# A change to a kernel

A Trainium2 kernel in Tile for eight cores. Each change is traced through the code before it is run; then its result is given, and at the end why.

## The inputs

From the reference program:

~~~python
D_MODEL = 2048
BATCH = 1
SEQ = 256
DEPTH = 2
N_MIXERS = 2
N_A_LAYERS = (DEPTH + 1) // 2
N_B_LAYERS = DEPTH // 2
SWA_HEADS = 32
SWA_KV_HEADS = 4
SWA_HEAD_DIM = D_MODEL // SWA_HEADS
SWA_GROUP = SWA_HEADS // SWA_KV_HEADS
SWA_WINDOW = 128
SWA_BLOCK = SWA_WINDOW
SWA_QKV_COLS = (SWA_HEADS + 2 * SWA_KV_HEADS) * SWA_HEAD_DIM
DIFF_HEADS = 16
DIFF_HEAD_DIM = D_MODEL // (2 * DIFF_HEADS)
DIFF_V_DIM = 2 * DIFF_HEAD_DIM
Q_BLOCK = 128
MEM_LEN = 256
X_HEADS = 4
X_HEAD_DIM = 128
X_WIDTH = X_HEADS * X_HEAD_DIM
D_FF = 5632
CONV_WIDTH = 3
RMS_EPS = 1e-6
NEG_INF = -1e30
kernel_name = "hybrid_swa_sink_diffattn_memxattn_convffn"
_drawn_inputs = setup_float32
def setup_float32(seed: int = 0) -> dict:
    key = jax.random.key(0)
    ks = iter(jax.random.split(key, 32))
    f32 = jnp.float32
    def normal(shape, scale):
        return jax.random.normal(next(ks), shape, f32) * scale
    def gain(shape):
        return 1.0 + normal(shape, 0.02)
    out_scale = (2.0 * DEPTH) ** -0.5
    return {
        "x": normal((BATCH, SEQ, D_MODEL), 1.0),
        "mem": normal((BATCH, MEM_LEN, D_MODEL), 1.0),
        "norm_mix": gain((DEPTH, D_MODEL)),
        "norm_cross": gain((DEPTH, D_MODEL)),
        "norm_mem": gain((DEPTH, D_MODEL)),
        "norm_ffn": gain((DEPTH, D_MODEL)),
        "norm_final": gain((D_MODEL,)),
        "swa_w_qkv": normal((N_A_LAYERS, D_MODEL, SWA_QKV_COLS), D_MODEL ** -0.5),
        "swa_w_o": normal((N_A_LAYERS, SWA_HEADS * SWA_HEAD_DIM, D_MODEL), (SWA_HEADS * SWA_HEAD_DIM) ** -0.5 * out_scale),
        "swa_sinks": normal((N_A_LAYERS, SWA_HEADS), 0.5),
        "diff_w_qkv": normal((N_B_LAYERS, D_MODEL, 3 * D_MODEL), D_MODEL ** -0.5),
        "diff_w_o": normal((N_B_LAYERS, DIFF_HEADS * DIFF_V_DIM, D_MODEL), (DIFF_HEADS * DIFF_V_DIM) ** -0.5 * out_scale),
        "diff_lambda_q1": normal((N_B_LAYERS, DIFF_HEAD_DIM), 0.1),
        "diff_lambda_k1": normal((N_B_LAYERS, DIFF_HEAD_DIM), 0.1),
        "diff_lambda_q2": normal((N_B_LAYERS, DIFF_HEAD_DIM), 0.1),
        "diff_lambda_k2": normal((N_B_LAYERS, DIFF_HEAD_DIM), 0.1),
        "diff_subln": gain((N_B_LAYERS, DIFF_V_DIM)),
        "x_w_q": normal((DEPTH, D_MODEL, X_WIDTH), D_MODEL ** -0.5),
        "x_w_kv": normal((DEPTH, D_MODEL, 2 * X_WIDTH), D_MODEL ** -0.5),
        "x_w_o": normal((DEPTH, X_WIDTH, D_MODEL), X_WIDTH ** -0.5 * out_scale),
        "ffn_w_up": normal((DEPTH, D_MODEL, 2 * D_FF), D_MODEL ** -0.5),
        "ffn_conv_w": normal((DEPTH, CONV_WIDTH, 2 * D_FF), CONV_WIDTH ** -0.5),
        "ffn_conv_b": normal((DEPTH, 2 * D_FF), 0.02),
        "ffn_w_down": normal((DEPTH, D_FF, D_MODEL), D_FF ** -0.5 * out_scale),
    }
def setup_float32(seed=0):
    import zlib
    import numpy as np
    out = dict(_drawn_inputs(seed))
    spreads = {}
    factors = {'norm_mix': 4.917,
     'norm_cross': 8.0,
     'norm_mem': 8.0,
     'norm_ffn': 4.617,
     'norm_final': 2.787,
     'swa_sinks': 3.119,
     'diff_lambda_q2': 8.0,
     'diff_subln': 8.0,
     'ffn_conv_b': 4.715}
    for name, (base, spread) in spreads.items():
        noise = np.random.default_rng([zlib.crc32(name.encode()), seed]).standard_normal(out[name].shape)
        drawn = base * np.exp(spread * noise) if base else spread * noise
        out[name] = __import__('jax').numpy.asarray(drawn.astype(out[name].dtype))
    for name, factor in factors.items():
        out[name] = (out[name] * factor).astype(out[name].dtype)
    return out
def setup_inputs():
    return {k: jnp.asarray(v).astype(jnp.bfloat16) for k, v in setup_float32(0).items()}
~~~

## The kernel

This version passes the check below.

~~~python
import math
import numpy as np
import concourse.bass as bass
from concourse import mybir
BF = mybir.dt.bfloat16
F32 = mybir.dt.float32
F16 = mybir.dt.float16
ALU = mybir.AluOpType
ACT = mybir.ActivationFunctionType
AX = mybir.AxisListType
RING = 24
DEPTH = 2
DEP = mybir.DependencyInfo(mybir.DependencyClass.Sync, mybir.DependencyReason.DATA)
SHARED_SLOT = {'hni0': 'oT', 'hni1': 'vT', 'o32': 'hg', 'qT0': 'qT', 'oT0': 'oT', 'mine': 'hnc', 'y': 'hnc', 'kvT': 'vT', 'cP': 'P', 'cPT': 'PT', 'cD': 'D', 'sq': 'vT'}
GROUPS = [list(range(8))]
ALL = ("core_a", "core_b", "hbm")
EPS = 1e-6
LAMBDA_INIT = 0.8 - 0.6 * math.exp(-0.3 * 1)
def input_shard_spec():
    return {
        "swa_w_o": (None, ALL, None),
        "swa_sinks": (None, ALL),
        "diff_w_o": (None, ALL, None),
        "ffn_w_down": (None, ALL, None),
    }
def _distance_tables():
    i = np.arange(128)[:, None].astype(np.float32)
    j = np.arange(128)[None, :].astype(np.float32)
    masked = np.float32(1e30)
    cur = np.where(i >= j, i - j, masked)
    swa_prev = np.where(j > i, i - j + 128, masked)
    full_prev = i - j + 128
    return np.concatenate([swa_prev, cur, full_prev], axis=1).astype(np.float32)
def _slope_table():
    t = np.zeros((8, 8), np.float32)
    for r in range(8):
        for k in range(4):
            t[r, k] = -(2.0 ** (-8.0 * (4 * r + k + 1) / 32))
        for k in range(2):
            t[r, 4 + k] = -(2.0 ** (-8.0 * (2 * r + k + 1) / 16))
    return t
def kernel(tc, ins, outs):
    nc = tc.nc
    from contextlib import ExitStack
    with ExitStack() as es:
        _body(tc, nc, ins, outs[0], es)
CHAIN, SIDE, QKV, DOWN, UP = range(5)
class _Plan:
    def __init__(self, tc):
        self.tc = tc
        self.pe_ns = 0.0
        self.events = set()
    def run(self, stages):
        live = [[g, CHAIN, 0.0, None] for g in stages]
        clock = 0.0
        while live:
            able = [x for x in live if x[3] is None or x[3] in self.events]
            now = [x for x in able if x[2] <= clock]
            if not now:
                clock = min(x[2] for x in able)
                continue
            x = min(now, key=lambda x: x[1])
            self.pe_ns = 0.0
            try:
                if x[1] == CHAIN:
                    with self.tc.high_priority():
                        r = next(x[0])
                else:
                    r = next(x[0])
            except StopIteration:
                live.remove(x)
                clock += self.pe_ns
                continue
            clock += self.pe_ns
            if isinstance(r, str):
                x[3] = r
            else:
                x[1], x[2], x[3] = r[0], clock + r[1], None
class _Tensor:
    def __init__(self, engine, plan):
        self.engine, self.plan = engine, plan
    def matmul(self, out, lhsT, rhs, **kw):
        n = 1
        for d in rhs.shape[1:]:
            n *= d
        self.plan.pe_ns += max(27.0, n * (2.05 if rhs.dtype == F32 else 0.513))
        return self.engine.matmul(out, lhsT, rhs, **kw)
def _body(tc, nc, ins, out, es):
    V, S, G = nc.vector, nc.scalar, nc.gpsimd
    plan = _Plan(tc)
    T = _Tensor(nc.tensor, plan)
    const = es.enter_context(tc.sbuf_pool(name="const", bufs=1))
    wp = es.enter_context(tc.sbuf_pool(name="wp", bufs=1))
    wk = es.enter_context(tc.sbuf_pool(name="wk", bufs=2))
    pp = es.enter_context(tc.psum_pool(name="pp", bufs=8))
    def ctile(shape, dt, name):
        return const.tile(shape, dt, name=name)
    def wt(shape, dt, name, X):
        tag = SHARED_SLOT.get(name, name)
        return wk.tile(shape, dt, name=f"{name}{X}", tag=f"{tag}{X}", bufs=1)
    def psum(tag):
        return pp.tile([128, 512], F32, name=tag, tag=tag, bufs={"p0": 2, "p1": 2, "pf": 4}[tag])
    S.preload_act_table_set("natural_log_exp_and_others")
    pid = nc.sync.partition_id()
    pidg = nc.gpsimd.partition_id()
    recent = []
    def ring(shape, dt, name):
        return wp.tile(shape, dt, name=name, tag="w", bufs=RING)
    def load(dst, src):
        d = nc.sync.dma_start(out=dst, in_=src)
        if len(recent) >= DEPTH:
            tc.add_manual_dep(d.ins, recent[-DEPTH].ins.name, DEP, reason="bound the bytes queued ahead of an exchange")
        recent.append(d)
    def wload(src):
        t = ring([128, src.shape[0] // 128, src.shape[1]], BF, "w")
        load(t[:], src.rearrange("(a p) n -> p a n", p=128))
        return t
    def wload2(src):
        return [wload(src[1024 * n:1024 * n + 1024, :]) for n in range(2)]
    xs = ring([32, 2048], BF, "xsh")
    for X in range(2):
        nc.sync.dma_start(out=xs[16 * X:16 * X + 16, :], in_=ins["x"][0, bass.ds(pid * 16 + X * 128, 16), :])
    kz0 = ctile([128, 2, 256], F32, "kz0")
    kz1 = ctile([128, 2, 2, 256], F16, "kz1")
    qz = [[ctile([128, 4, 128], (F32, F16)[l], f"qz{l}{X}") for X in range(2)] for l in range(2)]
    act5 = [ctile([128, 128], F16, f"act5_{X}") for X in range(2)]
    for t in (kz0, kz1, *qz[0], *qz[1], *act5):
        G.memset(t[:], 0.0)
    dist_d = nc.inline_tensor(_distance_tables(), name="dist_tab")
    slope_d = nc.inline_tensor(_slope_table(), name="slope_tab")
    ident_d = nc.inline_tensor(np.eye(128, dtype=np.float32), name="ident_tab")
    identf = ctile([128, 128], F32, "identf")
    S.dma_start(out=identf[:], in_=ident_d[:, :])
    g_nat = ctile([128, 128], BF, "g_nat")
    for n, key in enumerate(("norm_mix", "norm_cross", "norm_mem", "norm_ffn")):
        S.dma_start(out=g_nat[32 * n:32 * n + 32, :], in_=ins[key][:, :].rearrange("l (a p) -> (l a) p", p=128))
    gf_nat = ctile([16, 128], BF, "gf_nat")
    S.dma_start(out=gf_nat[:], in_=ins["norm_final"][:].rearrange("(a p) -> a p", p=128))
    ident = ctile([128, 128], BF, "ident")
    V.tensor_copy(ident[:], identf[:])
    ones_d = ctile([128, 128], F32, "ones_d")
    V.memset(ones_d[:], 1.0 / 2048)
    ones_v = ctile([128, 128], BF, "ones_v")
    V.memset(ones_v[:], 1.0 / 128)
    eps = ctile([128, 1], F32, "eps")
    V.memset(eps[:], EPS)
    gT = ctile([128, 9, 16], F32, "gT")
    ps = psum("pf")
    T.matmul(ps[:, 0:128], g_nat[:], ident[:], start=True, stop=True)
    V.tensor_copy(gT[:, 0:8].rearrange("p n a -> p (n a)"), ps[:, 0:128])
    G_MIX, G_CROSS, G_MEM, G_FFN, G_FIN = 0, 2, 4, 6, 8
    wq_src = ins["swa_w_qkv"][0]
    hp = pid // 2
    mt = ring([128, 2048], BF, "mt")
    load(mt[:], ins["mem"][0, bass.ds((pid % 2) * 128, 128), :])
    w_q0 = wload2(wq_src[:, bass.ds(pid * 256, 256)])
    w_kv0 = ring([128, 16, 128], BF, "w")
    load(w_kv0[:, :, 0:64], wq_src[:, bass.ds(hp * 64 + 2048, 64)].rearrange("(a p) n -> p a n", p=128))
    load(w_kv0[:, :, 64:128], wq_src[:, bass.ds(hp * 64 + 2304, 64)].rearrange("(a p) n -> p a n", p=128))
    hn0 = [[ring([128, 8, 256], F16, f"hn0_{X}{n}") for n in range(2)] for X in range(2)]
    for t in (*hn0[0], *hn0[1]):
        G.memset(t[:, 0, 0:1], 0.0)
    memT = [ring([128, 16, 128], F16, "memT") for n in range(3)]
    a2a_lo = [ring([128, 8, 256], F16, f"a2a_lo{X}") for X in range(2)]
    for t in (*memT, *a2a_lo):
        G.memset(t[:, 0, 0:1], 0.0)
    dist = ctile([128, 384], F32, "dist")
    slope = ctile([128, 8], F32, "slope")
    sinkb16 = ctile([128, 4], BF, "sinkb16")
    sinkb = ctile([128, 4], F32, "sinkb")
    bm0 = ctile([128, 4, 256], F32, "bm0")
    bm1 = bm0
    lq = ctile([128, 4, 64], BF, "lq")
    gsub16 = ctile([128, 1], BF, "gsub16")
    gsub = ctile([128, 1], F32, "gsub")
    lamv = ctile([128, 4], F32, "lamv")
    cw_nat = [ctile([44, 128], BF, f"cw_nat{l}") for l in range(2)]
    cw = ctile([128, 88], F32, "cw")
    def load_positions():
        S.dma_start(out=dist[:], in_=dist_d[:, :])
        G.dma_start(out=slope[:], in_=slope_d[bass.ds(pidg, 1), :].broadcast_to([128, 8]))
        G.dma_start(out=sinkb16[:], in_=ins["swa_sinks"][:, :].broadcast_to([128, 4]))
    def positions0():
        V.tensor_copy(sinkb[:], sinkb16[:])
        for k in range(4):
            V.tensor_scalar(bm0[:, k, :], dist[:, 0:256], slope[:, k:k + 1], None, ALU.mult)
    def load_small():
        todo = []
        def later(out, in_):
            todo.append(lambda: G.dma_start(out=out, in_=in_))
        for l in range(2):
            for kind in range(2):
                base = pidg * 704 + 5632 * kind
                later(
                    cw_nat[l][15 * kind:15 * kind + 15, :],
                    ins["ffn_conv_w"][l, :, bass.ds(base, 640)].rearrange("k (c p) -> k c p", p=128),
                )
                later(
                    cw_nat[l][30:33, 64 * kind:64 * kind + 64],
                    ins["ffn_conv_w"][l, :, bass.ds(base + 640, 64)],
                )
                later(
                    cw_nat[l][33 + 5 * kind:38 + 5 * kind, :],
                    ins["ffn_conv_b"][l, bass.ds(base, 640)].rearrange("(c p) -> c p", p=128),
                )
                later(
                    cw_nat[l][43:44, 64 * kind:64 * kind + 64],
                    ins["ffn_conv_b"][l:l + 1, bass.ds(base + 640, 64)],
                )
        for n, key in enumerate(("diff_lambda_q1", "diff_lambda_k1", "diff_lambda_q2", "diff_lambda_k2")):
            later(lq[:, n, :], ins[key][:, :].broadcast_to([128, 64]))
        later(gsub16[:], ins["diff_subln"][0, :].rearrange("(p o) -> p o", o=1))
        return todo
    ag_q = [ctile([128, 8, 256], F16, f"ag_q{X}") for X in range(2)]
    ag_f = ag_q
    a2a_hi = [ctile([128, 8, 256], F16, f"a2a_hi{X}") for X in range(2)]
    kvall = [ctile([128, 8, 192], F32, "kvall0"), ctile([128, 8, 256], F16, "kvall1")]
    kall = [kvall[0][:, :, 0:128], kvall[1][:, :, 0:128]]
    vall = [kvall[0][:].bitcast(F16)[:, :, 256:384], kvall[1][:, :, 128:256]]
    evout = [t[:].rearrange("p r f -> p (r f)").bitcast(BF) for t in ag_q]
    cc = es.enter_context(
        tc.collective(
            replica_groups=GROUPS,
            shared_outs=[t[:] for t in (*hn0[0], *hn0[1], *ag_q, *a2a_hi, *a2a_lo, *kvall)],
            sems=24,
        )
    )
    used = [0]
    def gather(dst, src, pattern="R p f -> S p R f"):
        sem = cc.sems[used[0]]
        used[0] += 1
        inc = cc.remote_dma_broadcast_einops(dst, src[:], remote_sem=sem, repeat=pattern)
        cc.wait_inc(sem, inc, acquire=[dst])
    def alltoall(dst, src):
        dst = dst[:]
        sem = cc.sems[used[0]]
        used[0] += 1
        inc = cc.remote_dma_broadcast_einops(dst, src[:], remote_sem=sem, rearrange="R p S f -> S p R f")
        cc.wait_inc(sem, inc, acquire=[dst])
    h = [ctile([128, 256], F32, f"h{X}") for X in range(2)]
    def kt(t, a):
        return t[:].rearrange("p r (a t) -> p r a t", a=16)[:, :, a, :]
    def rstd_rows(t):
        junk = wk.tile([128, 2048], BF, name="junk", tag="send")
        ms = wk.tile([128, 1], F32, name="ms", tag="ms")
        S.activation(junk[:], t[:], ACT.Square, accum_out=ms[:])
        ln = wk.tile([128, 1], F32, name="lnr", tag="lnr")
        S.activation(ln[:], ms[:], ACT.Ln, bias=eps[:], scale=1.0 / 2048)
        r = wk.tile([128, 1], F32, name="rr", tag="rr")
        S.activation(r[:], ln[:], ACT.Exp, scale=-0.5)
        return r
    def split_diag(r):
        hi = wk.tile([128, 128], BF, name="dgh", tag="dgh", bufs=1)
        V.tensor_scalar(hi[:], ident[:], r[:], None, ALU.mult)
        lo = wk.tile([128, 128], BF, name="dgl", tag="dgl", bufs=1)
        V.scalar_tensor_tensor(lo[:], ident[:], r[:], hi[:], ALU.mult, ALU.subtract)
        return hi, lo
    def transposed_scaled(t, dg, q):
        ps = psum("pf")
        for k in range(4):
            a = 4 * q + k
            for n in range(2):
                T.matmul(ps[:, 128 * k:128 * k + 128], t[:, 128 * a:128 * a + 128], dg[n][:], start=(n == 0), stop=(n == 1))
        return ps[:].rearrange("p (a t) -> p a t", a=4)
    def gained(dst_hi, dst_lo, ps, gi, q):
        g = gT[:, gi, 4 * q:4 * q + 4].unsqueeze(2).broadcast_to([128, 4, 128])
        if dst_lo is None:
            V.tensor_tensor(dst_hi[:, 4 * q:4 * q + 4, :], ps, g, ALU.mult)
            return
        t32 = wk.tile([128, 4, 128], F32, name="t32", tag="ge", bufs=1)
        V.tensor_tensor(t32[:], ps, g, ALU.mult)
        S.copy(dst_hi[:, 4 * q:4 * q + 4, :], t32[:])
        V.tensor_tensor(dst_lo[:, 4 * q:4 * q + 4, :], t32[:], dst_hi[:, 4 * q:4 * q + 4, :], ALU.subtract)
    def init_resid():
        ps = psum("p0")
        for a in range(16):
            T.matmul(ps[:, 32 * a:32 * a + 32], xs[:, 128 * a:128 * a + 128], ident[0:32, 0:32], start=True, stop=True)
        for X in range(2):
            eng = V.tensor_copy if X == 0 else S.copy
            eng(h[X][:].rearrange("p (a t) -> p a t", a=16), ps[:].rearrange("p (a x t) -> p x a t", a=16, x=2)[:, X])
    def init_half(X):
        both = [wt([128, 256], F16, f"hni{n}", X) for n in range(2)]
        hi, lo = [t[:].rearrange("p (a t) -> p a t", a=16) for t in both]
        yield from norm_local(X, G_MIX, hi, lo)
        for n in range(2):
            gather(hn0[X][n][:], both[n])
        yield QKV, 7000
    def norm_local(X, gi, dst, lo=None):
        sq = wt([128, 256], F32, "ln2", X)
        S.activation(sq[:], h[X][:], ACT.Square)
        red = wt([128, 16], F32, "red", X)
        V.tensor_reduce(red[:], sq[:].rearrange("p (a t) -> p t a", a=16), AX.X, ALU.add)
        yield CHAIN, 1000
        ps = psum(f"p{X}")
        T.matmul(ps[:, 0:16], ones_d[:], red[:], start=True, stop=True)
        hg = wt([128, 16, 16], F32, "hg", X)
        V.tensor_tensor(
            hg[:], h[X][:].rearrange("p (a t) -> p a t", a=16),
            gT[:, gi, :].unsqueeze(2).broadcast_to([128, 16, 16]), ALU.mult,
        )
        ln = wt([128, 16], F32, "lnl", X)
        S.activation(ln[:], ps[:, 0:16], ACT.Ln, bias=eps[:])
        r = wt([128, 16], F32, "rl", X)
        S.activation(r[:], ln[:], ACT.Exp, scale=-0.5)
        rb = r[:].unsqueeze(1).broadcast_to([128, 16, 16])
        if lo is None:
            V.tensor_tensor(dst, hg[:], rb, ALU.mult)
        else:
            V.tensor_tensor(hg[:], hg[:], rb, ALU.mult)
            S.copy(dst, hg[:])
            V.tensor_tensor(lo, hg[:], dst, ALU.subtract)
    def add_received(X, bufs):
        ps = psum(f"p{X}")
        n = 0
        for r in range(8):
            for buf in bufs:
                T.matmul(ps[:, 0:256], ident[:], buf[:, r, :], start=(n == 0), stop=(n == 8 * len(bufs) - 1))
                n += 1
        V.tensor_tensor(h[X][:], h[X][:], ps[:, 0:256], ALU.add)
    def project_out(X, lhs, rhs, nk, dst, alt, tag=None, split=False, cls=CHAIN):
        sends = [wk.tile([128, 8, 256], F16, name="send", tag="send") for _ in range(1 + split)]
        views = [t[:].rearrange("p s (a t) -> p a s t", a=16) for t in sends]
        for q in range(4):
            yield cls, 0
            ps = psum(tag or f"p{X}")
            for k in range(4):
                a = 4 * q + k
                for j in range(nk):
                    T.matmul(ps[:, 128 * k:128 * k + 128], lhs(j, a), rhs(j), start=(j == 0), stop=(j == nk - 1))
            d = [v[:, 4 * q:4 * q + 4] for v in views]
            src = ps[:].rearrange("p (a s t) -> p a s t", a=4, s=8)
            if split:
                S.copy(d[0], src)
                V.tensor_tensor(d[1], src, d[0], ALU.subtract)
            elif (q + alt) % 2 == 0:
                V.tensor_copy(d[0], src)
            else:
                S.copy(d[0], src)
        for buf, t in zip(dst, sends):
            alltoall(buf, t)
        yield CHAIN, 6500 if split else 4800
    v0 = ctile([128, 2, 2, 64], F16, "v0")
    v1 = ctile([128, 2, 256], F16, "v1")
    def softmax_heads(X, sc, kn, sink):
        mx = wt([128, 4], F32, "mx", X)
        V.tensor_reduce(mx[:], sc, AX.X, ALU.max)
        if sink:
            V.tensor_tensor(mx[:], mx[:], sinkb[:], ALU.max)
        nm = wt([128, 4], F32, "nm", X)
        V.tensor_scalar(nm[:], mx[:], -1.0, None, ALU.mult)
        P = wt([128, 4, kn], F16, "P", X)
        sums = wt([128, 4], F32, "sums", X)
        for k in range(4):
            S.activation(P[:, k, 0:kn], sc[:, k, :], ACT.Exp, bias=nm[:, k:k + 1], accum_out=sums[:, k:k + 1])
        if sink:
            se = wt([128, 4], F32, "se", X)
            V.tensor_tensor(se[:], sinkb[:], nm[:], ALU.add)
            S.activation(se[:], se[:], ACT.Exp)
            V.tensor_tensor(sums[:], sums[:], se[:], ALU.add)
        r = wt([128, 4], F32, "rs", X)
        V.reciprocal(r[:], sums[:])
        return P, r
    def diags(X, r):
        D = wt([128, 4, 128], F16, "D", X)
        for k in range(4):
            V.tensor_scalar(D[:, k, :], ident[:], r[:, k:k + 1], None, ALU.mult)
        return D
    def qkv0(X):
        hn = [t[:].rearrange("p r (a t) -> p a r t", a=16) for t in hn0[X]]
        ps = psum(f"p{X}")
        for j in range(3):
            for a in range(16):
                if a % 8 == 0:
                    yield QKV, 0
                for n in range(2):
                    w = w_q0[a // 8][:, a % 8, 128 * j:128 * j + 128] if j < 2 else w_kv0[:, a, :]
                    T.matmul(ps[:, 128 * j:128 * j + 128], w, hn[n][:, a], start=(a == 0 and n == 0), stop=(a == 15 and n == 1))
        qT = wt([128, 2, 128], F32, "qT0", X)
        S.mul(qT[:].rearrange("p j t -> p (j t)"), ps[:, 0:256], 0.125)
        V.tensor_copy(kz0[0:64, 0, 128 * X:128 * X + 128], ps[0:64, 256:384])
        V.tensor_copy(kz0[64:128, 1, 128 * X:128 * X + 128], ps[0:64, 256:384])
        kvT = wt([128, 128], F32, "kvT", X)
        S.copy(kvT[:], ps[:, 256:384])
        yield CHAIN, 700
        ps = psum(f"p{X}")
        T.matmul(ps[:, 0:128], kvT[:], identf[:], start=True, stop=True)
        S.copy(v0[:, X, 0, :], ps[:, 64:128])
        V.tensor_tensor(v0[:, X, 1, :], ps[:, 64:128], v0[:, X, 0, :], ALU.subtract)
        return qT
    def attn0(X, qT, wo):
        kn = 128 * (X + 1)
        lo = 128 * (1 - X)
        sc = wt([128, 4, kn], F32, "sc", X)
        for j in range(2):
            ps = psum(f"p{X}")
            for i in range(2):
                T.matmul(ps[:, kn * i:kn * i + kn], qT[:, j, :], kz0[:, i, 0:kn], start=True, stop=True)
            V.tensor_tensor(
                sc[:, 2 * j:2 * j + 2, 0:kn], ps[:, 0:2 * kn].rearrange("p (i k) -> p i k", i=2),
                bm0[:, 2 * j:2 * j + 2, lo:256], ALU.add,
            )
        P, r = softmax_heads(X, sc[:, :, 0:kn], kn, True)
        PT = wt([128, X + 1, 4, 128], F16, "PT", X)
        for b in range(X + 1):
            yield CHAIN, (3600 + 800 * X if b == 0 else 0)
            ps = psum(f"p{X}")
            for k in range(4):
                T.matmul(ps[:, 128 * k:128 * k + 128], P[:, k, 128 * b:128 * b + 128], ident[:], start=True, stop=True)
            eng = V.tensor_copy if b == 0 else S.copy
            eng(PT[:, b].rearrange("p k t -> p (k t)"), ps[:])
        yield CHAIN, 900
        ps = psum(f"p{X}")
        for k in range(4):
            for b in range(X + 1):
                for n in range(2):
                    T.matmul(ps[:, 64 * k:64 * k + 64], PT[:, b, k, :], v0[:, b, n, :], start=(b == 0 and n == 0), stop=(b == X and n == 1))
        o = wt([128, 4, 64], F32, "o32", X)
        V.tensor_tensor(o[:], ps[:, 0:256].rearrange("p (k c) -> p k c", k=4), r[:].unsqueeze(2).broadcast_to([128, 4, 64]), ALU.mult)
        yield CHAIN, 600
        ps = psum(f"p{X}")
        of = o[:].rearrange("p k c -> p (k c)")
        for j in range(2):
            T.matmul(ps[:, 128 * j:128 * j + 128], of[:, 128 * j:128 * j + 128], identf[:], start=True, stop=True)
        oT = wt([128, 4, 128], F16, "oT0", X)
        S.copy(oT[:, 0:2].rearrange("p j t -> p (j t)"), ps[:, 0:256])
        V.tensor_tensor(oT[:, 2:4].rearrange("p j t -> p (j t)"), ps[:, 0:256], oT[:, 0:2].rearrange("p j t -> p (j t)"), ALU.subtract)
        yield CHAIN, 900
        yield from project_out(X, lambda j, a: wo[j % 2][:, 0, 128 * a:128 * a + 128], lambda j: oT[:, j, :], 4, (a2a_hi[X], a2a_lo[X]), X, split=True)
    def qkv1(X, wq, wkk, wv):
        hn = ag_q[X]
        qT = wt([128, 2, 128], F16, "qT", X)
        ps = psum(f"p{X}")
        for j in range(2):
            for a in range(16):
                if a % 8 == 0:
                    yield QKV, 0
                T.matmul(ps[:, 128 * j:128 * j + 128], wq[a // 8][:, a % 8, 128 * j:128 * j + 128], kt(hn, a), start=(a == 0), stop=(a == 15))
        S.mul(qT[:].rearrange("p j t -> p (j t)"), ps[:, 0:256], 0.125)
        ps = psum(f"p{X}")
        for j in range(2):
            for a in range(16):
                if a % 8 == 0:
                    yield QKV, 0
                T.matmul(ps[:, 128 * j:128 * j + 128], wkk[a // 8][:, a % 8, 128 * j:128 * j + 128], kt(hn, a), start=(a == 0), stop=(a == 15))
        for m in range(2):
            eng = V.tensor_copy if m == 0 else S.copy
            eng(
                kz1[64 * m:64 * m + 64, :, m, 128 * X:128 * X + 128],
                ps[64 * m:64 * m + 64, 0:256].rearrange("p (j t) -> p j t", j=2),
            )
        ps = psum(f"p{X}")
        for j in range(2):
            for a in range(16):
                if a % 8 == 0:
                    yield QKV, 0
                T.matmul(ps[:, 128 * j:128 * j + 128], wv[a // 8][:, a % 8, 128 * j:128 * j + 128], kt(hn, a), start=(a == 0), stop=(a == 15))
        vT = wt([128, 256], F16, "vT", X)
        S.copy(vT[:], ps[:, 0:256])
        yield CHAIN, 500
        ps = psum(f"p{X}")
        for j in range(2):
            T.matmul(ps[:, 128 * j:128 * j + 128], vT[:, 128 * j:128 * j + 128], ident[:], start=True, stop=True)
        V.tensor_copy(v1[:, X, :], ps[:, 0:256])
        return qT
    def attn1(X, qT, wo):
        kn = 128 * (X + 1)
        lo = 128 * (1 - X)
        sc = wt([128, 4, kn], F32, "sc", X)
        for j in range(2):
            ps = psum(f"p{X}")
            for m in range(2):
                T.matmul(ps[:, kn * m:kn * m + kn], qT[:, j, :], kz1[:, j, m, 0:kn], start=True, stop=True)
            V.tensor_tensor(
                sc[:, 2 * j:2 * j + 2, 0:kn], ps[:, 0:2 * kn].rearrange("p (i k) -> p i k", i=2),
                bm1[:, j, lo:256].unsqueeze(1).broadcast_to([128, 2, kn]), ALU.add,
            )
        P, r = softmax_heads(X, sc[:, :, 0:kn], kn, False)
        V.tensor_tensor(r[:], r[:], lamv[:], ALU.mult)
        D = diags(X, r)
        AT = wt([128, X + 1, 4, 128], F16, "PT", X)
        for b in range(X + 1):
            yield CHAIN, (3600 + 800 * X if b == 0 else 0)
            ps = psum(f"p{X}")
            for j in range(2):
                for m in range(2):
                    T.matmul(ps[:, 128 * j:128 * j + 128], P[:, 2 * j + m, 128 * b:128 * b + 128], D[:, 2 * j + m, :], start=(m == 0), stop=(m == 1))
            eng = V.tensor_copy if b == 0 else S.copy
            eng(AT[:, b, 0:2].rearrange("p k t -> p (k t)"), ps[:, 0:256])
        yield CHAIN, 700
        po = psum(f"p{X}")
        for j in range(2):
            for b in range(X + 1):
                T.matmul(po[:, 128 * j:128 * j + 128], v1[:, b, 128 * j:128 * j + 128], AT[:, b, j, :], start=(b == 0), stop=(b == X))
        sq = wt([128, 256], BF, "sq", X)
        S.activation(sq[:], po[:, 0:256], ACT.Square)
        yield CHAIN, 600
        pn = psum(f"p{X}")
        T.matmul(pn[:, 0:256], ones_v[:], sq[:], start=True, stop=True)
        ln = wt([128, 256], F32, "ln2", X)
        S.activation(ln[:], pn[:, 0:256], ACT.Ln, bias=eps[:])
        S.activation(ln[:], ln[:], ACT.Exp, scale=-0.5)
        oT = wt([128, 2, 128], F16, "oT", X)
        V.scalar_tensor_tensor(oT[:].rearrange("p j t -> p (j t)"), po[:, 0:256], gsub[:], ln[:], ALU.mult, ALU.mult)
        yield CHAIN, 1500
        yield from project_out(X, lambda j, a: wo[j][:, 0, 128 * a:128 * a + 128], lambda j: oT[:, j, :], 2, (a2a_hi[X],), X)
    def mem_norm():
        dg = split_diag(rstd_rows(mt))
        for q in range(4):
            yield SIDE, 1300
            ps = transposed_scaled(mt, dg, q)
            gained(memT[0], memT[2], ps, G_MEM, q)
            gained(memT[1], None, ps, G_MEM + 1, q)
    def mem_kv(l, wkk, wv):
        parts = [memT[l], memT[2]][:2 - l]
        ps = psum("pf")
        for a in range(16):
            if a % 8 == 0:
                yield SIDE, 0
            for n, m in enumerate(parts):
                T.matmul(ps[:, 0:128], wkk[:, a, :], m[:, a, :], start=(a == 0 and n == 0), stop=(a == 15 and n == 1 - l))
        yield SIDE, 0
        for a in range(16):
            T.matmul(ps[:, 128:256], memT[l][:, a, :], wv[:, a, :], start=(a == 0), stop=(a == 15))
        if l == 0:
            kv = wk.tile([128, 192], F32, name="kvs0", tag="kvs", bufs=1)
            vd = kv[:].bitcast(F16)[:, 256:384]
        else:
            kv = wk.tile([128, 256], F16, name="kvs1", tag="kvs", bufs=1)
            vd = kv[:, 128:256]
        S.mul(kv[:, 0:128], ps[:, 0:128], 128.0 ** -0.5)
        S.copy(vd, ps[:, 128:256])
        gather(kvall[l][:], kv)
        plan.events.add(f"kv{l}")
    def cross(X, l, wq, wo):
        n = 2 - l
        if l == 0:
            add_received(X, (a2a_hi[X], a2a_lo[X]))
            plan.events.add(f"cross0{X}")
        else:
            add_received(X, (a2a_hi[X],))
        hn = wt([128, 16, 32], F16, "hnc", X)
        yield from norm_local(X, G_CROSS + l, hn[:, :, 0:16], hn[:, :, 16:32] if l == 0 else None)
        yield CHAIN, 1800 if l == 0 else 1300
        ps = psum(f"p{X}")
        for c in range(4):
            for a in range(16):
                T.matmul(ps[:, 32 * c:32 * c + 16 * n], wq[a // 4][:, a % 4, 128 * c:128 * c + 128], hn[:, a, 0:16 * n], start=(a == 0), stop=(a == 15))
        qd = qz[l][X][:].rearrange("p c n -> p (c n)")
        qd = bass.AP(tensor=qd.tensor, offset=qd.offset, ap=[qd.ap[0], [160, 4], [1, 16]])
        pq = ps[:, 0:128].rearrange("p (c t) -> p c t", c=4)
        V.tensor_copy(qd, pq[:, :, 0:16])
        if l == 0:
            V.tensor_tensor(qd, qd, pq[:, :, 16:32], ALU.add)
        yield CHAIN, 900 if l == 0 else 500
        ps = psum(f"p{X}")
        for c in range(4):
            T.matmul(ps[:, 0:256], qz[l][X][:, c, :], kall[l][:, 2 * c:2 * c + 2, :], start=(c == 0), stop=(c == 3))
        mx = wt([128, 1], F32, "cmx", X)
        V.tensor_reduce(mx[:], ps[:, 0:256], AX.X, ALU.max, negate=True)
        P = wt([128, 256], F16, "cP", X)
        sm = wt([128, 1], F32, "csm", X)
        S.activation(P[:], ps[:, 0:256], ACT.Exp, bias=mx[:], accum_out=sm[:])
        r = wt([128, 1], F32, "crs", X)
        V.reciprocal(r[:], sm[:])
        D = wt([128, 128], F16, "cD", X)
        V.tensor_scalar(D[:], ident[:], r[:], None, ALU.mult)
        yield CHAIN, 2000
        ps = psum(f"p{X}")
        for b in range(2):
            T.matmul(ps[:, 128 * b:128 * b + 128], P[:, 128 * b:128 * b + 128], D[:], start=True, stop=True)
        PT = wt([128, 2, 128], F16, "cPT", X)
        V.tensor_copy(PT[:].rearrange("p b t -> p (b t)"), ps[:, 0:256])
        yield CHAIN, 700
        ps = psum(f"p{X}")
        for c in range(4):
            for b in range(2):
                T.matmul(ps[:, 16 * c:16 * c + 16], vall[l][:, 2 * c + b, :], PT[:, b, 32 * c:32 * c + 16], start=(b == 0), stop=(b == 1))
        oT = wt([128, 4, 16], F16, "coT", X)
        S.copy(oT[:].rearrange("p c t -> p (c t)"), ps[:, 0:64])
        yield CHAIN, 400
        ps = psum(f"p{X}")
        for a in range(16):
            for c in range(4):
                T.matmul(ps[:, 16 * a:16 * a + 16], wo[c][:, 0, 128 * a:128 * a + 128], oT[:, c, :], start=(c == 0), stop=(c == 3))
        V.tensor_tensor(h[X][:], h[X][:], ps[:, 0:256], ALU.add)
        mine = wt([128, 256], F16, "mine", X)
        yield from norm_local(X, G_FFN + l, mine[:].rearrange("p (a t) -> p a t", a=16))
        gather(ag_f[X][:], mine)
        plan.events.add(f"gather{l}{X}")
        yield UP, 4500
    uu = [None, None]
    def ffn(X, l, wg, wu, wd):
        hn = ag_f[X]
        if X == 0:
            uu[l] = wk.tile([128, 11, 258], F16, name="uu", tag="uu", bufs=1)
            G.memset(uu[l][:, :, 0:2], 0.0)
        u = uu[l]
        off = 2 + 128 * X
        b0 = 44 * l
        ab = wk.tile([128, 11, 128], F16, name="ab", tag="ab")
        def wcol(kind, c):
            w = (wg, wu)[kind][c // 2]
            if kind == 1 and c == 4:
                return lambda a: w[:, a, :]
            return lambda a: w[a // 8][:, a % 8, 128 * (c % 2):128 * (c % 2) + 128]
        def conv(slot, ps_ap, w_of, bias):
            acc = wk.tile([128, 128], F32, name="acc", tag="acc", bufs=4)
            S.activation(acc[:], ps_ap, ACT.Identity, bias=cw[:, bias:bias + 1], scale=cw[:, w_of(2):w_of(2) + 1])
            V.scalar_tensor_tensor(acc[:], u[:, slot, off - 1:off + 127], cw[:, w_of(1):w_of(1) + 1], acc[:], ALU.mult, ALU.add)
            V.scalar_tensor_tensor(ab[:, slot, :], u[:, slot, off - 2:off + 126], cw[:, w_of(0):w_of(0) + 1], acc[:], ALU.mult, ALU.add)
        def gate(g, n, up, dst):
            gm = wk.tile([128, 2, 128], F16, name="gm", tag="gm")
            e = wk.tile([128, 2, 128], F32, name="ge", tag="ge", bufs=1)
            p = g.shape[0]
            gmv, ev = gm[0:p, 0:n], e[0:p, 0:n]
            V.tensor_scalar(gmv, g, -40.0, None, ALU.max)
            S.activation(ev, gmv, ACT.Exp, scale=-1.0)
            S.activation(ev, ev, ACT.Ln, bias=1.0)
            S.activation(gmv, ev, ACT.Exp, scale=-1.0)
            V.tensor_tensor(dst, g, up, ALU.mult)
            V.tensor_tensor(dst, dst, gmv, ALU.mult)
        act = wk.tile([128, 5, 128], F16, name="act", tag="act")
        for c in (5, 0, 1, 2, 3, 4):
            ps = psum("pf")
            if c < 5:
                for kind in range(2):
                    w = wcol(kind, c)
                    for a in range(16):
                        if a % 8 == 0:
                            yield UP, 0
                        T.matmul(ps[:, 128 * kind:128 * kind + 128], w(a), kt(hn, a), start=(a == 0), stop=(a == 15))
                S.copy(u[:, c:c + 6:5, off:off + 128], ps[:, 0:256].rearrange("p (k t) -> p k t", k=2))
                for kind in range(2):
                    conv(5 * kind + c, ps[:, 128 * kind:128 * kind + 128], lambda k, kind=kind: b0 + 15 * kind + 5 * k + c, b0 + 33 + 5 * kind + c)
            else:
                wmix = wmix_of(wg, wu)
                for a in range(16):
                    if a % 8 == 0:
                        yield UP, 0
                    T.matmul(ps[:, 0:128], wmix(a), kt(hn, a), start=(a == 0), stop=(a == 15))
                S.copy(u[:, 10, off:off + 128], ps[:, 0:128])
                conv(10, ps[:, 0:128], lambda k: b0 + 30 + k, b0 + 43)
            if c in (1, 3, 4):
                c0 = c & 6
                gate(ab[:, c0:c + 1, :], c + 1 - c0, ab[:, 5 + c0:6 + c, :], act[:, c0:c + 1, :])
            elif c == 5:
                up5 = wk.tile([64, 1, 128], F16, name="up5", tag="up5", bufs=1)
                S.copy(up5[:, 0, :], ab[64:128, 10, :])
                gate(ab[0:64, 10:11, :], 1, up5[:], act5[X][0:64].unsqueeze(1))
        plan.events.add(f"up{l}{X}")
        yield DOWN, 3200
        yield from project_out(
            X, lambda j, a: wd[j][:, 0, 128 * a:128 * a + 128],
            lambda j: act[:, j, :] if j < 5 else act5[X][:], 6, (a2a_hi[X],), X, "pf", cls=DOWN,
        )
    def wmix_of(wg, wu):
        w = wg[2]
        return lambda a: w[a // 8][:, a % 8, 128:256]
    def load_ffn(l):
        src = ins["ffn_w_up"][l]
        wg, wu = [], []
        last = [ring([128, 8, 256], BF, "w") for _ in range(2)]
        for n in range(2):
            rows = src[1024 * n:1024 * n + 1024, :]
            load(last[n][:, :, 0:192], rows[:, bass.ds(pid * 704 + 512, 192)].rearrange("(a p) n -> p a n", p=128))
            load(last[n][:, :, 192:256], rows[:, bass.ds(pid * 704 + 6272, 64)].rearrange("(a p) n -> p a n", p=128))
        for n in range(2):
            for kind, lst in ((0, wg), (1, wu)):
                lst.append(wload2(src[:, bass.ds(pid * 704 + 5632 * kind + 256 * n, 256)]))
        wg.append(last)
        wu.append(wload(src[:, bass.ds(pid * 704 + 6144, 128)]))
        wd = []
        for c in range(6):
            t = ring([128, 1, 2048], BF, "w")
            if c < 5:
                load(t[:, 0, :], ins["ffn_w_down"][l, 128 * c:128 * c + 128, :])
            else:
                load(t[64:128, 0, :], ins["ffn_w_down"][l, 0:64, :])
                load(t[0:64, 0, :], ins["ffn_w_down"][l, 640:704, :])
            wd.append(t)
        return wg, wu, wd
    def after_ffn(X, l):
        add_received(X, (a2a_hi[X],))
        if l == 0:
            mine = wt([128, 256], F16, "mine", X)
            yield from norm_local(X, G_MIX + 1, mine[:].rearrange("p (a t) -> p a t", a=16))
            gather(ag_q[X][:], mine)
            yield QKV, 4500
        else:
            y = wt([128, 16, 16], F16, "y", X)
            yield from norm_local(X, G_FIN, y[:])
            ys = wk.tile([16, 2048], BF, name="ys", tag="send")
            yield CHAIN, 1300
            for q in range(4):
                yield CHAIN, 0
                ps = psum(f"p{X}")
                for k in range(4):
                    T.matmul(ps[0:16, 128 * k:128 * k + 128], y[:, 4 * q + k, :], ident[:], start=True, stop=True)
                eng = V.tensor_copy if q % 2 == 0 else S.copy
                eng(ys[:, 512 * q:512 * q + 512], ps[0:16, :])
            gather(evout[X], ys, "R p f -> S (R p) f")
            nc.sync.dma_start(out=out[0, 128 * X:128 * X + 128, :], in_=evout[X])
    def load_xkv(l):
        return [wload(ins["x_w_kv"][l, :, bass.ds(hp * 128 + 512 * n, 128)]) for n in range(2)]
    def load_xq(l):
        return [wload(ins["x_w_q"][l, 512 * n:512 * n + 512, :]) for n in range(4)]
    def load_xo(l):
        return [wload(ins["x_w_o"][l, 128 * c:128 * c + 128, :]) for c in range(4)]
    load_positions()
    wkv0 = load_xkv(0)
    w_o0 = [wload(ins["swa_w_o"][0, 128 * j:128 * j + 128, :]) for j in range(2)]
    small = load_small()
    wkv1 = load_xkv(1)
    w_xq0 = load_xq(0)
    w_xo0 = load_xo(0)
    ffn0_w = load_ffn(0)
    wd_src = ins["diff_w_qkv"][0]
    w1 = [wload2(wd_src[:, bass.ds(pid * 256 + 2048 * n, 256)]) for n in range(3)]
    w_o1 = [wload(ins["diff_w_o"][0, 128 * j:128 * j + 128, :]) for j in range(2)]
    w_xq1 = load_xq(1)
    w_xo1 = load_xo(1)
    ffn1_w = load_ffn(1)
    lp = ctile([128, 2, 64], F32, "lp")
    ls = ctile([128, 2], F32, "ls")
    le = ctile([128, 2], F32, "le")
    def conv_params(l):
        ps = psum("pf")
        T.matmul(ps[:, 0:44], cw_nat[l][:], ident[0:44, 0:44], start=True, stop=True)
        T.matmul(ps[:, 128:144], gf_nat[:], ident[0:16, 0:16], start=True, stop=True)
        V.tensor_copy(cw[:, 44 * l:44 * l + 44], ps[:, 0:44])
        V.tensor_copy(gT[:, 8], ps[:, 128:144])
    def diff_params():
        for k in range(2):
            V.tensor_scalar(bm1[:, k, 0:128], dist[:, 256:384], slope[:, 4 + k:5 + k], None, ALU.mult)
            V.tensor_scalar(bm1[:, k, 128:256], dist[:, 128:256], slope[:, 4 + k:5 + k], None, ALU.mult)
        V.tensor_scalar(gsub[:], gsub16[:], 1.0 - LAMBDA_INIT, None, ALU.mult)
        for n in range(2):
            V.tensor_tensor(lp[:, n, :], lq[:, 2 * n, :], lq[:, 2 * n + 1, :], ALU.mult)
        V.tensor_reduce(ls[:], lp[:], AX.X, ALU.add)
        S.activation(le[:], ls[:], ACT.Exp)
        V.memset(lamv[:], 1.0)
        for k in (1, 3):
            V.tensor_tensor(lamv[:, k:k + 1], le[:, 1:2], le[:, 0:1], ALU.subtract)
            V.tensor_scalar(lamv[:, k:k + 1], lamv[:, k:k + 1], -LAMBDA_INIT, None, ALU.add)
    def half(X):
        done = plan.events.add
        if X == 0:
            init_resid()
        else:
            yield "init0"
        done(f"init{X}")
        yield from init_half(X)
        qT = yield from qkv0(X)
        done(f"qkv0{X}")
        yield "positions"
        if X == 1:
            yield "qkv00"
        yield from attn0(X, qT, w_o0)
        done(f"attn0{X}")
        yield "kv0"
        yield from cross(X, 0, w_xq0, w_xo0)
        yield "conv"
        if X == 1:
            yield "up00"
        yield from ffn(X, 0, *ffn0_w)
        yield from after_ffn(X, 0)
        qT = yield from qkv1(X, *w1)
        done(f"qkv1{X}")
        yield "diff"
        if X == 1:
            yield "qkv10"
        yield from attn1(X, qT, w_o1)
        yield "kv1"
        yield from cross(X, 1, w_xq1, w_xo1)
        if X == 1:
            yield "up10"
        yield from ffn(X, 1, *ffn1_w)
        yield from after_ffn(X, 1)
    def side():
        yield "init1"
        yield SIDE, 2500
        positions0()
        plan.events.add("positions")
        for later in small[:8]:
            later()
        yield SIDE, 0
        yield from mem_norm()
        yield "qkv00"
        yield SIDE, 0
        yield from mem_kv(0, *wkv0)
        yield "attn00"
        yield SIDE, 0
        conv_params(0)
        plan.events.add("conv")
        yield "cross00"
        yield SIDE, 0
        yield from mem_kv(1, *wkv1)
        yield "gather01"
        for later in small[8:]:
            later()
        yield "up00"
        yield SIDE, 0
        conv_params(1)
        diff_params()
        plan.events.add("diff")
    E = mybir.EngineType
    with tc.manual_schedule(engines={E.PE, E.Pool, E.SP}):
        plan.run([half(0), half(1), side()])
~~~

## The check

Each version is built for the chip and then run in the instruction-level simulator with its race detector on. The run must end, and the outputs must be finite and agree with the reference within bounds. A version can fail by a data race, a semaphore race, a deadlock, NaN or inf, wrong values, a read of memory that it has not written, or a refusal by the build. The simulator fills memory that was never written with NaN and refuses most reads of bytes that still belong to an earlier tile. Tile gives a tile its slot at its first write; tiles of one tag take their slots in the order in which the code first writes them, while other ready work may be reordered; a deadlock over slots is found when the kernel is built.

## Change 1, to the kernel above

~~~diff
--- before.py
+++ after.py
@@ -284,7 +284,9 @@
         yield from norm_local(X, G_MIX, hi, lo)
         for n in range(2):
             gather(hn0[X][n][:], both[n])
-        yield QKV, 7000
+        plan.events.add(f"gathered{X}")
+        yield QKV, 6000
+    marks = {}
     def norm_local(X, gi, dst, lo=None):
         sq = wt([128, 256], F32, "ln2", X)
         S.activation(sq[:], h[X][:], ACT.Square)
@@ -307,8 +309,8 @@
             V.tensor_tensor(dst, hg[:], rb, ALU.mult)
         else:
             V.tensor_tensor(hg[:], hg[:], rb, ALU.mult)
-            S.copy(dst, hg[:])
-            V.tensor_tensor(lo, hg[:], dst, ALU.subtract)
+            marks["hi"] = S.copy(dst, hg[:])
+            marks["lo"] = V.tensor_tensor(lo, hg[:], dst, ALU.subtract)
     def add_received(X, bufs):
         ps = psum(f"p{X}")
         n = 0
@@ -338,7 +340,7 @@
                 S.copy(d[0], src)
         for buf, t in zip(dst, sends):
             alltoall(buf, t)
-        yield CHAIN, 6500 if split else 4800
+        yield CHAIN, 9000 if split else 4500
     v0 = ctile([128, 2, 2, 64], F16, "v0")
     v1 = ctile([128, 2, 256], F16, "v1")
     def softmax_heads(X, sc, kn, sink):
@@ -503,8 +505,8 @@
         V.scalar_tensor_tensor(oT[:].rearrange("p j t -> p (j t)"), po[:, 0:256], gsub[:], ln[:], ALU.mult, ALU.mult)
         yield CHAIN, 1500
         yield from project_out(X, lambda j, a: wo[j][:, 0, 128 * a:128 * a + 128], lambda j: oT[:, j, :], 2, (a2a_hi[X],), X)
-    def mem_norm():
-        dg = split_diag(rstd_rows(mt))
+    def mem_norm(r):
+        dg = split_diag(r)
         for q in range(4):
             yield SIDE, 1300
             ps = transposed_scaled(mt, dg, q)
@@ -587,7 +589,7 @@
         yield from norm_local(X, G_FFN + l, mine[:].rearrange("p (a t) -> p a t", a=16))
         gather(ag_f[X][:], mine)
         plan.events.add(f"gather{l}{X}")
-        yield UP, 4500
+        yield UP, 6500 if l == 0 else 4500
     uu = [None, None]
     def ffn(X, l, wg, wu, wd):
         hn = ag_f[X]
@@ -648,11 +650,28 @@
                 S.copy(up5[:, 0, :], ab[64:128, 10, :])
                 gate(ab[0:64, 10:11, :], 1, up5[:], act5[X][0:64].unsqueeze(1))
         plan.events.add(f"up{l}{X}")
-        yield DOWN, 3200
-        yield from project_out(
-            X, lambda j, a: wd[j][:, 0, 128 * a:128 * a + 128],
-            lambda j: act[:, j, :] if j < 5 else act5[X][:], 6, (a2a_hi[X],), X, "pf", cls=DOWN,
-        )
+        if X == 0:
+            yield f"gather{l}1"
+        yield DOWN, 1200
+        send = wk.tile([128, 8, 256], F16, name="send", tag="send")
+        view = send[:].rearrange("p s (a t) -> p a s t", a=16)
+        banks = [psum("pf") for _ in range(4)]
+        order = (0, 1, 2, 3, 5, 4)
+        for part in (order[:5], order[5:]):
+            for q in range(4):
+                yield DOWN, 0
+                for k in range(4):
+                    a = 4 * q + k
+                    for j in part:
+                        T.matmul(
+                            banks[q][:, 128 * k:128 * k + 128], wd[j][:, 0, 128 * a:128 * a + 128],
+                            act[:, j, :] if j < 5 else act5[X][:], start=(j == 0 and k == 0), stop=(j == 4 and k == 3),
+                        )
+                if part == order[5:]:
+                    src = banks[q][:].rearrange("p (a s t) -> p a s t", a=4, s=8)
+                    (V.tensor_copy if (q + X) % 2 == 0 else S.copy)(view[:, 4 * q:4 * q + 4], src)
+        alltoall(a2a_hi[X], send)
+        yield CHAIN, 4500
     def wmix_of(wg, wu):
         w = wg[2]
         return lambda a: w[a // 8][:, a % 8, 128:256]
@@ -708,11 +727,12 @@
         return [wload(ins["x_w_o"][l, 128 * c:128 * c + 128, :]) for c in range(4)]
     load_positions()
     wkv0 = load_xkv(0)
+    wkv0_load = recent[-2]
     w_o0 = [wload(ins["swa_w_o"][0, 128 * j:128 * j + 128, :]) for j in range(2)]
     small = load_small()
-    wkv1 = load_xkv(1)
     w_xq0 = load_xq(0)
     w_xo0 = load_xo(0)
+    wkv1 = load_xkv(1)
     ffn0_w = load_ffn(0)
     wd_src = ins["diff_w_qkv"][0]
     w1 = [wload2(wd_src[:, bass.ds(pid * 256 + 2048 * n, 256)]) for n in range(3)]
@@ -779,12 +799,18 @@
     def side():
         yield "init1"
         yield SIDE, 2500
-        positions0()
+        yield "gathered1"
+        yield SIDE, 0
+        with tc.issue_after(marks["lo"].ins):
+            positions0()
+        with tc.issue_after(marks["hi"].ins):
+            r = rstd_rows(mt)
+        tc.add_manual_dep(wkv0_load.ins, marks["lo"].ins.name, DEP, reason="the first exchange goes ahead of these loads")
         plan.events.add("positions")
         for later in small[:8]:
             later()
         yield SIDE, 0
-        yield from mem_norm()
+        yield from mem_norm(r)
         yield "qkv00"
         yield SIDE, 0
         yield from mem_kv(0, *wkv0)
~~~

### Trace

**Step 1. Hunks in order.**
- `init_half`: adds event `gathered{X}`; QKV delay 7000 becomes 6000; new dict `marks`.
- `norm_local`: `marks["hi"]` and `marks["lo"]` keep the split's two instructions.
- `project_out`: delays become 9000/4500.
- `mem_norm(r)`: the row statistics come from the caller.
- `cross`: UP delay is 6500 for l=0.
- `ffn`: half 0 waits for `gather{l}1`; four `pf` banks stay open over two parts; only one `start` per bank; `send` is filled in part 2.
- Loads: `wkv0_load = recent[-2]`; `wkv1` moves behind `w_xo0` in ring tag `w` (24 slots).
- `side`: waits for `gathered1`; two `issue_after` blocks; one manual dependency.

**Step 2. PSUM flags in the down projection.** The flags are `start=(j == 0 and k == 0)` and `stop=(j == 4 and k == 3)`, with `order = (0, 1, 2, 3, 5, 4)`. For q=0, part 1, k=0: j=0 starts, and j=1,2,3,5 add into columns 0..127. For k=1, j=0 has no start. Does it add onto old contents? The Trainium skill's PSUM page says a `first_mm` matmul clears the bits over the whole 2 KiB bank on the quadrants written. Here M=128, so all four quadrants are cleared. Columns 128..255 have clear bits, so k=1, j=0 overwrites, and j=1,2,3,5 add. k=2 and k=3 behave likewise. No later start falls in that bank, so part 2 (j=4) adds in all four column blocks, and k=3 carries the stop. The copy from the bank is traced after that stop. Six products are summed per block, each once. `part == order[5:]` compares (4,) with the tuple, so the evacuation happens only in part 2.

**Step 3. Four open `pf` banks.** `pf` has `bufs` 4. Part 1 writes q=0..3 and releases none before part 2. If another coroutine holds an unfinished `pf` tile when DOWN begins, q=3 waits for a slot that only later PE instructions free, and PE order is fixed by `manual_schedule`. So who can be mid-tile? Users are `ffn` of the other half (UP), `mem_norm`, `mem_kv` and `conv_params` (SIDE).

SIDE first: after `up00` and `gather01`, `side` has class SIDE, below UP and DOWN numerically, so `conv_params(1)` is issued before half 0's DOWN, which also waits 1200. Its tile is freed by V copies, needing no later matmul. `mem_kv(1)` precedes `yield "gather01"` in `side`.

**Step 4. Half 1's `ffn` at l=0, with plan numbers.** Half 1 enters `ffn` only after `up00` and after gather01+6500. The danger is a start before up00+1200, that is, gather01 more than 5300 ahead of up00.

Running the plan: the first `gathered1` is near 1.5 µs; half 0's QKV runs 7.5 to 14.8 µs; its split projection ends near 29.8, and `attn00` comes at 38.8. `gather00` falls near 55.7, so UP is due at 62.2. Half 1's projection ends near 52.3; at 61.3 it resumes with `add_received`, ending near 63.4. Half 1's remaining chain is about 13.8 µs of delays and PE work plus waits behind 525 ns UP steps, so `gather01` is near 78.3. Half 0's UP needs 11.6 µs of PE plus about 6.0 of chain work, so `up00` is near 81. Half 0's DOWN starts near 82.2, while half 1's UP is due near 84.8. The margin is about 2.6 µs, larger than the error of this hand count. Once DOWN is running it is class 3 against UP 4, and its `yield DOWN, 0` keeps it able, so half 1 cannot slip between parts. If `gather01` came after `up00`, the gap would be 1200 against 6500, also safe.

**Step 5. The same at l=1 and for half 1.** At l=1, half 0's UP ends near 156 and `gather11` is near 167. Half 0's DOWN begins 1200 after it, half 1's UP 4500 after it: DOWN wins. Half 1's DOWN at l=0 runs near 109 to 116, when half 0 is in `attn1` on tag `p0`; half 0's next `ffn` is due near 140. No other `pf` user is open. At l=1 half 0 is past its `ffn` when half 1's DOWN comes. Half 0's wait cannot itself lock: half 1 needs only `init0`, `qkv{l}0` and `up{l}0`, set before the yield, and `positions`, `kv`, `conv` and `diff`, which come from `side`.

**Step 6. Ring order.** Fourteen tiles precede `wkv0` (15,16); `w_o0` is 17,18; `w_xq0` 19..22; `w_xo0` 23..26; `wkv1` 27,28. Tiles 25..28 need slots from `xs`, `mt` and `w_q0`. `mem_norm` and both `qkv0` free them, all issued on PE before `mem_kv(1)` reads `wkv1`. `w_xo0[2..3]` need `xs` and `mt`, freed before `cross(0,0)`. Counting round the ring, tiles 34..36 follow `memT`, freed by `mem_kv(1)`; 37,38 (`wu[1]`) follow `a2a_lo`, freed by the two halves' `add_received`, ahead of half 0's c=2. `wd[5]` (45) takes a `w_xq0` slot, freed by half 1's query matmuls; the `gather01` wait puts DOWN behind them. At l=1, `wd[5]` (78) follows `w_xq1[0]` (54), likewise before `gather11`. No load waits on its own consumer.

**Step 7. Manual dependency.** `load` passes the later instruction first and the awaited name second, so `wkv0_load` waits for half 1's `lo`. `recent[-2]` is the first of two `wkv0` loads. SP then holds every later load. Does `lo` need one? It needs `xs` (issued earlier on SP), `g_nat` and `identf` (ACT queue) and a PE matmul on `red`. None lies behind `wkv0` on SP. No cycle. That the edge points to an instruction traced later is recorded by name; the printed lines show no refusal.

**Step 8. `issue_after` and `marks`.** `side` runs past `gathered1` near 2.9 µs; `cross` rewrites `marks` only much later, so both entries are half 1's initial split. `lo` is on V as `positions0` is; `hi` is on S as `rstd_rows` is. Neither target waits on the block. `r` is written by `S.activation` before `split_diag(r)`.

**Step 9. Other slots and rows.** `send` gets its slot at part 2's first copy, so a bank wait holds none; the alltoall follows all four copies. `act[:, 4]` is written by the c=4 gate before j=4. `act5` was zeroed and rows 0..63 written. Semaphore count and the order per buffer stay.

**Step 10. Forecast.** The riskiest new access is the first matmul for k=1..3 without start; the bank-wide clear from k=0 closes it. The four held banks come next, closed by `yield f"gather{l}1"` with class order and the delays. No fault was found; what remains is the hand-counted margin and an unprinted check of partial flags. A pass is expected.

Verdict before the run: it passes the check (chance of passing: 86 in 100).

### Result

The version passed the check.

## Why change 1 passed

A near version deadlocked:

~~~text
concourse.bass_interp.DeadlockException: Deadlock detected!
Tile w_337 (needed by I-338, InstDMACopy from kernel.py::110) is waiting for a slot of tag 'w' (without tag= or offset=, a tile's tag is its name) of pool 'wp' (bufs=24); all of that tag's slots are held by w_287, w_289, w_291, w_293, w_295, w_297, w_299, w_301, w_303, w_304, w_309, w_311, w_313, w_315, w_317, w_319, w_321, w_323, w_325, w_327, w_329, w_331, w_333, w_335.
If the tiles on a line above must be live at the same time, raise bufs= for their tag or give some of them another tag.
[cut]
~~~

From that version to this one:

~~~diff
--- before.py
+++ after.py
@@ -651,9 +651,11 @@
                 gate(ab[0:64, 10:11, :], 1, up5[:], act5[X][0:64].unsqueeze(1))
         plan.events.add(f"up{l}{X}")
+        if X == 0:
+            yield f"gather{l}1"
         yield DOWN, 1200
         send = wk.tile([128, 8, 256], F16, name="send", tag="send")
         view = send[:].rearrange("p s (a t) -> p a s t", a=16)
         banks = [psum("pf") for _ in range(4)]
-        order = (5, 0, 1, 2, 3, 4)
+        order = (0, 1, 2, 3, 5, 4)
         for part in (order[:5], order[5:]):
             for q in range(4):
@@ -664,5 +666,5 @@
                         T.matmul(
                             banks[q][:, 128 * k:128 * k + 128], wd[j][:, 0, 128 * a:128 * a + 128],
-                            act[:, j, :] if j < 5 else act5[X][:], start=(j == 5), stop=(j == 4),
+                            act[:, j, :] if j < 5 else act5[X][:], start=(j == 0 and k == 0), stop=(j == 4 and k == 3),
                         )
                 if part == order[5:]:
@@ -731,6 +733,6 @@
     w_xq0 = load_xq(0)
     w_xo0 = load_xo(0)
+    wkv1 = load_xkv(1)
     ffn0_w = load_ffn(0)
-    wkv1 = load_xkv(1)
     wd_src = ins["diff_w_qkv"][0]
     w1 = [wload2(wd_src[:, bass.ds(pid * 256 + 2048 * n, 256)]) for n in range(3)]
@@ -817,4 +819,7 @@
         conv_params(0)
         plan.events.add("conv")
+        yield "cross00"
+        yield SIDE, 0
+        yield from mem_kv(1, *wkv1)
         yield "gather01"
         for later in small[8:]:
@@ -825,7 +830,4 @@
         diff_params()
         plan.events.add("diff")
-        yield "up01"
-        yield SIDE, 0
-        yield from mem_kv(1, *wkv1)
     E = mybir.EngineType
     with tc.manual_schedule(engines={E.PE, E.Pool, E.SP}):
~~~

Ring tag `w` is the tightest place: 24 slots, and in each layer a `wd` tile is the 24th after the first query-weight tile (layer 0: 43 after 19 is `wd[3]`; layer 1: 78 after 54 is `wd[5]`). In layer 1 `wd[5]` gets that slot only after half 1's query matmuls have read the weights; in layer 0 `wkv1` is freed before them, so it is `wd[5]` (45) that waits for a `w_xq0` slot. PE keeps the traced order, so half 0's down projection must be traced after them. `yield f"gather{l}1"` does this: the event follows half 1's `cross`.

The near version lacked that line and read `j=5` first, 1200 after `up{l}0`. Its message fits `load_ffn`: w_303 and w_304 are `last`, w_287 to w_301 the four query and four output tiles before it, and w_337 the sixth `wd` tile. The 24 holders run from the first query tile to `wd[4]`. Half 0's matmul waits for w_337; w_337 waits for w_287; w_287's remaining reader, half 1's query matmul, stands later on PE. The layer is not named, but the list gives layer 1: in layer 0 `memT[1]`, which the near version's `mem_kv(1)` reads only after `up01`, would still hold a slot, and no `memT` tile is listed. The trace puts `up10` 11 µs before `gather11` there.

The near flags hid a second fault (not run): `start=(j == 5)` at each k clears the bank's written-bits, so the late `j=4` would overwrite columns 0 to 383. The Trainium skill's PSUM page gives that rule; `start=(j == 0 and k == 0)` starts once per bank.

On a chip. No chip run of this version is shown, and a pass in the simulator leaves that open.

The trace in hindsight. The forecast was right. Step 6 decided it: "the `gather01` wait puts DOWN behind them", and for layer 1 "`wd[5]` (78) follows `w_xq1[0]` (54)"; both counts hold. Step 2 closed the flag risk correctly.

Step 6 has at least two false phrases. The first is "`mem_norm` and both `qkv0` free them". Tile 25 takes the slot of `xs`, whose readers are in `init_resid`; that also runs earlier, so nothing changes. The second is "tiles 34..36 follow `memT`, freed by `mem_kv(1)`": only `memT[1]` waits for `mem_kv(1)`, while `memT[0]` and `memT[2]` are last read by `mem_kv(0)`, which runs earlier and is harmless.

Steps 4 and 5 rest on a hand-run clock; the build shows that no slot cycle arises, but not the 2.6 µs margin. The doubt in step 7 about an edge to an instruction traced later is settled: the build accepts it. Step 10's doubt about partial start and stop flags is settled for the build and simulator.

To carry over. When a change moves one half's matmuls earlier on an engine with fixed order, count for each weight tile they read the earlier tiles of the ring whose last reader is not traced before them, and check that these are fewer than the ring's `bufs`. When accumulation is split over parts within one PSUM bank on the same quadrants, check that only the first matmul there starts.
